# A change to a kernel

A Trainium2 kernel in Tile for eight cores. Each change is traced through the code before it is run; then its result is given, and at the end why.

## The inputs

From the reference program:

~~~python
D_MODEL = 1024
BATCH = 1
SEQ = 256
DEPTH = 2
GRID_W = 64
CTX_LEN = 256
ROPE_THETA = 10000.0
NORM_EPS = 1e-6
NEG_INF = -1e30
Q_BLOCK = 128
HEAD_DIM = 64
A_HEADS = 8
A_KV_HEADS = 2
B_HEADS = 8
B_KV_HEADS = 2
WINDOW = 128
A_Q_W = A_HEADS * HEAD_DIM
A_KV_W = A_KV_HEADS * HEAD_DIM
B_Q_W = B_HEADS * HEAD_DIM
B_KV_W = B_KV_HEADS * HEAD_DIM
EVEN_WIDTHS = (A_Q_W, A_KV_W, A_KV_W, B_Q_W, B_KV_W, B_KV_W)
EVEN_IN_W = sum(EVEN_WIDTHS)
EVEN_OUT_W = (A_HEADS + B_HEADS) * HEAD_DIM
C_HEADS = 8
C_Q_LORA = 384
C_KV_LORA = 256
C_NOPE = 128
C_ROPE = 64
C_V = 128
C_IN_W = C_Q_LORA + C_KV_LORA + C_ROPE
PEER_HEADS = 8
PEER_KEYS = 128
PEER_EXPERTS = PEER_KEYS * PEER_KEYS
PEER_KEY_DIM = 256
PEER_TOPK = 16
PEER_BLOCK = 128
N_EVEN = (DEPTH + 1) // 2
N_ODD = DEPTH // 2
kernel_name = "hybrid_gqa_swa_mla_peer_prefix_dit"
~~~

The reference program's inputs, by name, type and shape, before any split over the cores:

~~~text
x: bfloat16 [1, 256, 1024]
c: bfloat16 [1, 1024]
ctx: bfloat16 [1, 256, 1024]
c_ctx: bfloat16 [1024]
mod_w: bfloat16 [2, 1024, 6144]
mod_b: bfloat16 [2, 6144]
mix_norm: bfloat16 [2, 1024]
ffn_norm: bfloat16 [2, 1024]
even_w_in: bfloat16 [1, 1024, 1536]
even_w_out: bfloat16 [1, 1024, 1024]
a_q_norm: bfloat16 [1, 64]
a_k_norm: bfloat16 [1, 64]
b_q_norm: bfloat16 [1, 64]
b_k_norm: bfloat16 [1, 64]
b_sink: bfloat16 [1, 8]
mla_w_in: bfloat16 [1, 1024, 704]
mla_q_a_norm: bfloat16 [1, 384]
mla_kv_a_norm: bfloat16 [1, 256]
mla_w_uq: bfloat16 [1, 384, 1536]
mla_w_ukv: bfloat16 [1, 256, 2048]
mla_q_nope_norm: bfloat16 [1, 128]
mla_q_rope_norm: bfloat16 [1, 64]
mla_k_nope_norm: bfloat16 [1, 128]
mla_k_rope_norm: bfloat16 [1, 64]
mla_w_out: bfloat16 [1, 1024, 1024]
peer_w_query: bfloat16 [2, 1024, 2048]
peer_sub_keys: bfloat16 [2, 8, 2, 128, 128]
peer_u: bfloat16 [2, 16384, 1024]
peer_v: bfloat16 [2, 16384, 1024]
~~~

## The kernel

This version passes the check below. Parts that the changes do not touch are left out, as marked.

~~~python
import numpy as np
import concourse.bass as bass
from concourse import mybir
# ... lines 4 to 9 stand in the diff
F16 = mybir.dt.float16
F32 = mybir.dt.float32
U32 = mybir.dt.uint32
I32 = mybir.dt.int32
ACT = mybir.ActivationFunctionType
ALU = mybir.AluOpType
AX = mybir.AxisListType
PSUM = bass.MemoryType.PSUM
GROUPS = [list(range(8))]
ALL = ("core_a", "core_b", "hbm")
EPS = 1e-6
NEG = -1e30
def input_shard_spec():
    return {
        "mod_w": (None, None, ALL),
# ... lines 25 to 32 left out
def _rope():
    t = np.arange(256)
    row = (t // 64).astype(np.float32)
    col = (t % 64).astype(np.float32)
# ... lines 37 to 40 left out
    S = np.repeat(s, 2, axis=1)
# ... lines 42 to 51 left out
class K:
    pass
def kernel(tc, ins, outs):
    nc = tc.nc
    V, S, P, T, G = nc.vector, nc.scalar, nc.gpsimd, nc.tensor, nc.gpsimd
    sp = nc.sync
    pid = sp.partition_id()
# ... lines 59 to 73 left out
    msk = np.zeros((2, 128, 2, 256), np.float32)
    for qt in range(2):
        q = qt * 128 + np.arange(128)
        k = np.arange(256)
        msk[1, :, qt, :] = np.where(np.abs(k[None] - q[:, None]) <= 128, 0.0, NEG)
    import ml_dtypes
    d_rope = nc.inline_tensor(rope_np.reshape(256, 128), name="c_rope")
    d_ropo = nc.inline_tensor(rope_own.reshape(512, 128), name="c_ropo")
    d_pc = nc.inline_tensor(pc, name="c_pc")
    d_msk = nc.inline_tensor(msk.reshape(256, 512).astype(ml_dtypes.bfloat16), name="c_msk")
    d_idb = nc.inline_tensor(np.eye(128).astype(ml_dtypes.bfloat16), name="c_idb")
    d_idh = nc.inline_tensor(np.eye(128).astype(np.float16), name="c_idh")
# ... lines 86 to 96 stand in the diff
    ):
        def acc(shape, dt=F32):
            return pacc.tile(shape, dt, name="acc")
        def mm(shape, dt=F32):
            return pmm.tile(shape, dt, name="mm")
        def tr(shape, dt=F32):
            return ptr.tile(shape, dt, name="tr")
        fpool = tc.sbuf_pool(name="front", bufs=1, reuse_waits="tile")
        kp = fpool.__enter__()
        idb = cp.tile([128, 128], BF, name="idb")
        idh = cp.tile([128, 128], F16, name="idh")
        idf = cp.tile([128, 128], F32, name="idf")
        iota = cp.tile([128, 128], F16, name="iota")
        pcs = cp.tile([128, 32], F32, name="pcs")
        vecs = cp.tile([49, 128], BF, name="vecs")
        cc = cp.tile([16, 128], BF, name="cc")
        sp.dma_start(out=idb[:], in_=d_idb[:, :])
        sp.dma_start(out=cc[0:8, :], in_=ins["c"][0].rearrange("(k p) -> k p", p=128))
        sp.dma_start(out=cc[8:16, :], in_=ins["c_ctx"][:].rearrange("(k p) -> k p", p=128))
        sp.dma_start(out=vecs[0:16, :], in_=ins["mix_norm"][:, :].rearrange("l (k p) -> (l k) p", p=128))
        sp.dma_start(out=vecs[16:32, :], in_=ins["ffn_norm"][:, :].rearrange("l (k p) -> (l k) p", p=128))
        sp.dma_start(out=vecs[32:44, :], in_=ins["mod_b"][:, :].rearrange("l (k p) -> (l k) p", p=128))
        sp.dma_start(out=vecs[44:47, :], in_=ins["mla_q_a_norm"][:, :].rearrange("l (k p) -> (l k) p", p=128))
        sp.dma_start(out=vecs[47:49, :], in_=ins["mla_kv_a_norm"][:, :].rearrange("l (k p) -> (l k) p", p=128))
        sp.dma_start(out=idf[:], in_=d_idf[:, :])
        sp.dma_start(out=idh[:], in_=d_idh[:, :])
        modw = wp.tile([128, 8, 768], BF, name="modw", tag="tA")
        for hh in range(2):
            S.dma_start(
                out=modw[:, 4 * hh : 4 * hh + 4, :],
                in_=ins["mod_w"][0, 512 * hh : 512 * hh + 512].rearrange("(k p) n -> p k n", p=128),
            )
# ... lines 129 to 135 stand in the diff
        S_off = [(cb + (pid % 4) * 128, 0, 128), (cb + 512 + ((pid % 4) // 2) * 64, 128, 64), (cb + 640 + ((pid % 4) // 2) * 64, 192, 64)]
        for off, dst, n in S_off:
            sp.dma_start(
                out=win[:, :, dst : dst + n],
                in_=w0[:, bass.ds(off, n)].rearrange("(k p) n -> p k n", p=128),
            )
        rope = cp.tile([128, 2, 2, 64], F32, name="rope")
        sp.dma_start(out=rope[:], in_=d_rope[:, :].rearrange("(t p) (c n) -> p t c n", p=128, c=2))
        mask = cp.tile([128, 2, 256], BF, name="mask")
        sp.dma_start(out=mask[:], in_=d_msk[bass.ds((pid // 4) * 128, 128), :].rearrange("p (t k) -> p t k", t=2))
        gab = cp.tile([128, 4, 64], BF, name="gab")
        for n_, nm in enumerate(["a_q_norm", "b_q_norm", "a_k_norm", "b_k_norm"]):
            sp.dma_start(out=gab[:, n_, :], in_=ins[nm][0:1, :].to_broadcast([128, 64]))
        sink8 = cp.tile([128, 8], BF, name="sink8")
        sp.dma_start(out=sink8[:], in_=ins["b_sink"][0:1, :].to_broadcast([128, 8]))
        xo = kp.tile([64, 1024], BF, name="xo")
        sp.dma_start(out=xo[0:32, :], in_=ins["x"][0, bass.ds(pid * 32, 32), :])
        sp.dma_start(out=xo[32:64, :], in_=ins["ctx"][0, bass.ds(pid * 32, 32), :])
        sp.dma_start(out=iota[:], in_=d_iota[:, :])
        eps = cp.tile([128, 1], F32, name="eps")
# ... lines 156 to 167 stand in the diff
        V.tensor_scalar(e1[:], e1[:], 1.0, None, op0=ALU.add)
        V.reciprocal(e1[:], e1[:])
        V.tensor_tensor(e1[:], e1[:], cc[:], op=ALU.mult)
        slp = tr([128, 16])
        T.transpose(slp[:], e1[:], idf[0:16, 0:16])
        sl = cp.tile([128, 2, 2, 8], F16, name="sl")
        slv = slp[:].rearrange("p (s k) -> p s k", s=2)
        V.tensor_copy(sl[:, 0], slv)
        V.tensor_tensor(sl[:, 1], slv, sl[:, 0], op=ALU.subtract)
        vcp = tr([128, 49], BF)
        T.transpose(vcp[:], vecs[:], idb[0:49, 0:49])
        vc = cp.tile([128, 49], F32, name="vc")
        V.tensor_copy(vc[:], vcp[:])
        mixn = lambda l: vc[:, 8 * l : 8 * l + 8]
# ... lines 182 to 213 stand in the diff
        rstd(rs0[:], ss0[:], 1024, "a")
        xT = wp.tile([128, 8, 512], BF, name="xT", tag="tC")
        for k2 in range(4):
            p = tr([128, 2, 512], BF)
            for kk in range(2):
                for t in range(4):
                    k = 2 * k2 + kk
                    T.transpose(p[:, kk, t * 128 : (t + 1) * 128], xs[:, t, k * 128 : (k + 1) * 128], idb[:])
            if k2 % 2:
                V.tensor_copy(xT[:, 2 * k2 : 2 * k2 + 2, :], p[:])
            else:
                S.copy(xT[:, 2 * k2 : 2 * k2 + 2, :], p[:])
        xop = tr([128, 8, 64], BF)
        for k in range(8):
            T.transpose(xop[:, k, :], xo[:, k * 128 : (k + 1) * 128], idb[0:64, 0:64])
# ... lines 229 to 251 left out
        V.tensor_tensor(gg[:], gg[:], gt[:], op=ALU.add)
        Cg = cp.tile([128, 2, 3, 64], F32, name="Cg")
        Sg = cp.tile([128, 2, 3, 64], F32, name="Sg")
        gx = cp.tile([128, 3, 64], F32, name="gx")
# ... lines 256 to 262 left out
        snk = cp.tile([128, 2], F32, name="snk")
        sn16 = cp.tile([128, 2, 8], F32, name="sn16")
        V.tensor_tensor(sn16[:], pcs[:, 2:18].rearrange("p (h j) -> p h j", h=2), sink8[:].unsqueeze(1).to_broadcast([128, 2, 8]), op=ALU.mult)
        V.tensor_reduce(snk[:], sn16[:], axis=AX.X, op=ALU.add)
# ... lines 267 to 272 stand in the diff
            for hl in range(2):
                for k in range(8):
                    T.matmul(p[:], lhsT=hT[:, hl, k, t * 128 : (t + 1) * 128], rhs=win[:, k, :], start=(hl == 0 and k == 0), stop=(hl == 1 and k == 7))
            V.scalar_tensor_tensor(qkv[:, t, :], p[:], rs0[:, t : t + 1], swb[:, t // 2, :], op0=ALU.mult, op1=ALU.add)
        vhl = kp.tile([128, 2, 4, 64], F16, name="vhl")
        V.tensor_copy(vhl[:, 0], qkv[:, :, 192:256])
        V.tensor_tensor(vhl[:, 1], qkv[:, :, 192:256], vhl[:, 0], op=ALU.subtract)
# ... lines 280 to 282 left out
        V.tensor_reduce(ssq[:], sq[:].rearrange("p t (h d) -> p t h d", d=64), axis=AX.X, op=ALU.add)
# ... lines 284 to 293 left out
        V.tensor_tensor(r1[:, 0:2], r1[:, 0:2], r2[:], op=ALU.add)
        qn = kp.tile([128, 4, 2, 2, 64], F32, name="qn")
        V.tensor_tensor(qn[:, :, 0], r1[:, :, 0:2, :], rsq[:, :, 0:2].unsqueeze(3).to_broadcast([128, 4, 2, 64]), op=ALU.mult)
        for d in range(2):
            V.tensor_tensor(qn[:, :, 1, d, :], r1[:, :, 2, :], rsq[:, :, 2:3].to_broadcast([128, 4, 64]), op=ALU.mult)
        qkT = kp.tile([128, 2, 512], F32, name="qkT")
        for w in range(2):
            p = tr([128, 512])
            for t in range(4):
                T.transpose(p[:, t * 128 : (t + 1) * 128], qn[:, t, w].rearrange("p a b -> p (a b)"), idf[:])
            if w:
# ... lines 305 to 310 stand in the diff
            hs = slice(64 * h, 64 * h + 64)
            for qt in range(2):
                p = acc([128, 512])
                T.matmul(p[:], lhsT=qkT[hs, 0, qt * 128 : qt * 128 + 128], rhs=qkT[hs, 1, :], start=True, stop=False, skip_group_check=True)
                T.matmul(p[:, 0:256], lhsT=idb[:], rhs=mask[:, qt, :], start=False, stop=True, skip_group_check=True)
                V.reduce_max(mx[:, h, qt : qt + 1], p[:], axis=AX.X)
                sps[h, qt] = p[:]
            p = mm([128, 2, 256])
# ... lines 319 to 321 left out
            V.reduce_max(mx[:, h, 2:4], p[:], axis=AX.X)
        nm = kp.tile([128, 2, 4], F32, name="nm")
        snb = snk[:].unsqueeze(2).to_broadcast([128, 2, 4])
        V.tensor_tensor(mx[:], mx[:], snb, op=ALU.max)
        V.tensor_scalar(nm[:], mx[:], -1.0, None, op0=ALU.mult)
        es = kp.tile([128, 2, 4], F32, name="es")
# ... lines 328 to 334 stand in the diff
                S.activation(pr[:, h, qt, 0:n], sps[h, qt], ACT.Exp, bias=nm[:, h, qt : qt + 1], accum_out=zz[:, h, qt : qt + 1])
        V.tensor_tensor(zz[:], zz[:], es[:], op=ALU.add)
        V.reciprocal(zz[:], zz[:])
        pT = wp.tile([128, 2, 6, 256], F16, name="pT", tag="tA")
        for h in range(2):
            for qt in range(4):
                n = 512 if qt < 2 else 256
                V.tensor_scalar(pr[:, h, qt, 0:n], pr[:, h, qt, 0:n], zz[:, h, qt : qt + 1], None, op0=ALU.mult)
                nk = n // 128
                p = tr([128, 4, 128], F16)
                for kt in range(nk):
                    T.transpose(p[:, kt, :], pr[:, h, qt, kt * 128 : (kt + 1) * 128], idh[:])
                k0 = 0 if qt < 2 else 4
                dst = pT[:, h, k0 : k0 + nk, (qt % 2) * 128 : (qt % 2) * 128 + 128]
                if qt % 2:
                    V.tensor_copy(dst, p[:, 0:nk, :])
                else:
                    S.copy(dst, p[:, 0:nk, :])
        op = mm([128, 512])
# ... lines 354 to 362 left out
        opv = op[:].rearrange("p (s c t) -> p s c t", s=2, c=8)
        for s in range(2):
            sl_ = slice(32 * s, 32 * s + 32)
            S.copy(osd[:, :, 0, sl_], opv[:, s])
# ... lines 367 to 372 stand in the diff
            for mi in range(4):
                m = 4 * mh + mi
                for r in range(8):
                    T.matmul(p[:, mi, :], lhsT=wout[:, r, m * 128 : (m + 1) * 128], rhs=orc[:, r, :], start=(r == 0), stop=(r == 7))
            V.tensor_reduce(att[:, 4 * mh : 4 * mh + 4, :], p[:].rearrange("p m (h t) -> p m t h", h=2), axis=AX.X, op=ALU.add)
        def gated_add(dst, x, g, y, nt):
            ns = g.shape[2]
            v = lambda a: a.rearrange("p k (s t) -> p k s t", s=ns)
            tmp = st.tile([128, 8, 64], F32, name="gtmp")
            tv = tmp[:, :, 0:nt]
            V.tensor_tensor(v(tv), v(y), g.unsqueeze(3).to_broadcast([128, 8, ns, nt // ns]), op=ALU.mult)
            V.tensor_tensor(dst, x, tv, op=ALU.add)
        def norm_mod(dst, x, a, b, nt, tag):
            ns = a.shape[2]
            v = lambda q: q.rearrange("p k (s t) -> p k s t", s=ns)
            sqt = st.tile([128, 8, 64], F32, name="gtmp")
            sv = sqt[:, :, 0:nt]
            V.tensor_tensor(sv, x, x, op=ALU.mult)
            p = tr([128, 64])
            for k in range(8):
                T.matmul(p[:, 0:nt], lhsT=ones[:], rhs=sv[:, k, :], start=(k == 0), stop=(k == 7))
            rs = st.tile([128, 64], F32, name="rsn")
            rstd(rs[:, 0:nt], p[:, 0:nt], 1024, "n%d" % nt)
            V.tensor_tensor(dst, x, rs[:, 0:nt].unsqueeze(1).to_broadcast([128, 8, nt]), op=ALU.mult)
            V.tensor_tensor(v(dst), v(dst), a.unsqueeze(3).to_broadcast([128, 8, ns, nt // ns]), op=ALU.mult)
# ... lines 398 to 447 stand in the diff
                n = 0
                for hl in range(hls):
                    for k in range(8):
                        T.matmul(ps[:, 0:NT], lhsT=w.wq[:, k, p_ * 128 : (p_ + 1) * 128], rhs=h2r[:, :, hl, k, :], start=(n == 0), stop=(n == 8 * hls - 1))
                        n += 1
                qo = [qT[:, z, p_, 0:NT].rearrange("p (g s q) -> p s g q", s=8, g=ntt) for z in range(2)]
                qi = ps[:, 0:NT].rearrange("p (s g q) -> p s g q", s=8, g=ntt)
                S.copy(qo[0], qi)
                V.tensor_tensor(qo[1], qi, qo[0], op=ALU.subtract)
            sv = []
            for tt in range(ntt):
                if tt % 2 == 0:
                    ps = mm([128, 2, 2, 128])
                for p_ in range(2):
                    for hl in range(2):
                        lt = qT[:, hl, p_, 128 * tt : 128 * tt + 128]
                        T.matmul(ps[:, tt % 2, p_, :], lhsT=lt, rhs=w.kT[:, p_, :], start=(hl == 0), stop=(hl == 1))
# ... lines 465 to 479 stand in the diff
            cand = kp.tile([128, 4, NC_], F32, name="cand")
            code = kp.tile([128, 4, NC_], F32, name="code")
            for dst, src in ((cand, v16), (code, xf)):
                for a0, a1 in ((0, 1), (1, 2), (2, 3), (3, 4), (4, 5), (5, 8), (8, 16)):
                    off, n = crows[a0][1], crows[a0][2]
                    na = a1 - a0
                    V.tensor_tensor(
                        dst[:, 0:ntt, off : off + n * na].rearrange("p t (a b) -> p t a b", a=na),
                        src[:, 0:ntt, 0, a0:a1].unsqueeze(3).to_broadcast([128, ntt, na, n]),
                        src[:, 0:ntt, 1, 0:n].unsqueeze(2).to_broadcast([128, ntt, na, n]),
                        op=ALU.add,
# ... lines 491 to 493 left out
            c2 = kp.tile([128, 4, NC_], F32, name="c2")
            for tt in range(ntt):
                V.max(bv[:, tt, 0:8], cand[:, tt, :])
                V.max_index(bx[:, tt, 0:8], bv[:, tt, 0:8], cand[:, tt, :])
                V.match_replace(c2[:, tt, :], bv[:, tt, 0:8], cand[:, tt, :], -3.0e38)
                V.max(bv[:, tt, 8:16], c2[:, tt, :])
                V.max_index(bx[:, tt, 8:16], bv[:, tt, 8:16], c2[:, tt, :])
            bxf = kp.tile([128, 4, 16], F16, name="bxf")
# ... lines 502 to 511 stand in the diff
            V.tensor_scalar(cj[:, 0, 0:ntt], ci[:, 0:ntt], 7, None, op0=ALU.arith_shift_right)
            V.tensor_scalar(cj[:, 1, 0:ntt], ci[:, 0:ntt], 127, None, op0=ALU.bitwise_and)
            snd = kp.tile([128, 4, 3, 16], F16, name="snd")
            for q in range(2):
                V.tensor_copy(snd[:, 0:ntt, q, :], cj[:, q, 0:ntt])
            be = kp.tile([128, 4, 16], F32, name="be")
            bs = kp.tile([128, 4], F32, name="bs")
            V.tensor_tensor(be[:, 0:ntt], bv[:, 0:ntt], bv[:, 0:ntt, 0:1].to_broadcast([128, ntt, 16]), op=ALU.subtract)
            S.activation(be[:, 0:ntt], be[:, 0:ntt], ACT.Exp)
            V.tensor_reduce(bs[:, 0:ntt], be[:, 0:ntt], axis=AX.X, op=ALU.add)
            V.reciprocal(bs[:, 0:ntt], bs[:, 0:ntt])
            V.tensor_tensor(snd[:, 0:ntt, 2, :], be[:, 0:ntt], bs[:, 0:ntt].unsqueeze(2).to_broadcast([128, ntt, 16]), op=ALU.mult)
            rcv_ = kp.tile([16, 12, 8, 16], F16, name="rcv")
# ... lines 525 to 600 stand in the diff
        for o_, nm_, n_ in ((0, "mla_q_nope_norm", 128), (128, "mla_q_rope_norm", 64), (192, "mla_k_nope_norm", 128), (320, "mla_k_rope_norm", 64)):
            sp.dma_start(out=gm_[:, o_ : o_ + n_], in_=ins[nm_][0:1, :].to_broadcast([128, n_]))
        scl = 192.0**-0.5
        gqs = cp.tile([128, 192], F32, name="gqs")
        V.tensor_scalar(gqs[:], gm_[:, 0:192], scl, None, op0=ALU.mult)
        gks = cp.tile([128, 192], F32, name="gks")
        V.tensor_copy(gks[:], gm_[:, 192:384])
        Cq = cp.tile([128, 2, 64], F32, name="Cq")
        Sq = cp.tile([128, 2, 64], F32, name="Sq")
# ... lines 610 to 612 left out
            V.tensor_tensor(Sq[:, t, 0::2], rope[:, t, 1, 0::2], gpe[:, 1::2], op=ALU.mult)
            V.tensor_tensor(Sq[:, t, 1::2], rope[:, t, 1, 1::2], gpe[:, 0::2], op=ALU.mult)
        Co = cp.tile([64, 2, 64], F32, name="Co")
        gko = gks[0:64, 128:192]
# ... lines 617 to 622 stand in the diff
        V.tensor_copy(h3h[:], h3[:])
        pa = mm([64, 384])
        pb = mm([64, 320])
        for k in range(8):
            T.matmul(pa[:], lhsT=h3h[:, k, :], rhs=mwin[:, k, 0:384], start=(k == 0), stop=(k == 7))
        for k in range(8):
            T.matmul(pb[:], lhsT=h3h[:, k, :], rhs=mwin[:, k, 384:704], start=(k == 0), stop=(k == 7))
        ss3 = kp.tile([64, 3], F32, name="ss3")
        rs3 = kp.tile([64, 3], F32, name="rs3")
        for q, (ap, n) in enumerate(((pa[:], 384), (pb[:, 0:256], 256), (pb[:, 256:320], 64))):
            S.activation(junk[0:64, 0:n], ap, ACT.Square, accum_out=ss3[:, q : q + 1], scale=float(n) ** -0.5)
        rstd(rs3[:], ss3[:], 1, "c")
        cn = kp.tile([64, 704], F16, name="cn")
        S.activation(cn[:, 0:384], pa[:], ACT.Copy, scale=rs3[:, 0:1])
# ... lines 637 to 642 left out
        V.tensor_tensor(cn[:, 640:704], kr[:, 0], kr[:, 1], op=ALU.add)
        csd = kp.tile([128, 288], F16, name="csd")
        V.memset(csd[64:128, 224:288], 0.0)
        ps = tr([128, 288], F16)
        for k in range(3):
            T.transpose(ps[:, 32 * k : 32 * k + 32], cn[0:32, 128 * k : 128 * k + 128], idh[0:32, 0:32])
        for k in range(2):
            T.transpose(ps[:, 96 + 64 * k : 160 + 64 * k], cn[:, 384 + 128 * k : 512 + 128 * k], idh[0:64, 0:64])
        T.transpose(ps[0:64, 224:288], cn[:, 640:704], idh[0:64, 0:64])
# ... lines 652 to 659 stand in the diff
        V.tensor_copy(cka[:].rearrange("p k (r t) -> p r k t", r=8), ca[:, :, 96:224].rearrange("p r (k t) -> p r k t", k=2))
        ssm = kp.tile([128, 8], F32, name="ssm")
        rsm = kp.tile([128, 8], F32, name="rsm")
        qps, kps = [], []
        for qt in range(2):
            p = mm([128, 192])
            for k in range(3):
                T.matmul(p[:], lhsT=cqa[:, k, 128 * qt : 128 * qt + 128], rhs=wuq[:, k, :], start=(k == 0), stop=(k == 2))
            S.activation(junk[:, 0:128], p[:, 0:128], ACT.Square, accum_out=ssm[:, qt : qt + 1], scale=128.0**-0.5)
            S.activation(junk[:, 0:64], p[:, 128:192], ACT.Square, accum_out=ssm[:, 2 + qt : 3 + qt], scale=0.125)
            qps.append(p)
        for kt in range(4):
            p = acc([128, 256])
# ... lines 673 to 695 left out
        ps = tr([128, 2, 256], F16)
# ... lines 697 to 701 left out
        ps = tr([128, 512], F16)
# ... lines 703 to 709 left out
        for qt in range(2):
# ... lines 711 to 714 left out
            S.activation(pr1[:, qt], p[:], ACT.Exp, bias=m8[:, qt : qt + 1], accum_out=z8[:, qt : qt + 1])
            V.reciprocal(z8[:, qt : qt + 1], z8[:, qt : qt + 1])
            V.tensor_scalar(pr1[:, qt], pr1[:, qt], z8[:, qt : qt + 1], None, op0=ALU.mult)
            ps = tr([128, 4, 128], F16)
            for kt in range(4):
                T.transpose(ps[:, kt], pr1[:, qt, 128 * kt : 128 * kt + 128], idh[:])
            if qt:
                V.tensor_copy(pT1[:, :, 128 * qt : 128 * qt + 128], ps[:])
            else:
                S.copy(pT1[:, :, 128 * qt : 128 * qt + 128], ps[:])
        p = mm([128, 256])
        for kt in range(4):
            T.matmul(p[:], lhsT=vt1[:, kt], rhs=pT1[:, kt], start=(kt == 0), stop=(kt == 3))
        os1 = kp.tile([128, 8, 32], F16, name="os1")
# ... lines 729 to 734 stand in the diff
                T.matmul(p[:, m, :], lhsT=mwo[:, r, m * 128 : (m + 1) * 128], rhs=or1[:, r, :], start=(r == 0), stop=(r == 7))
        lat = lambda g: g[:, :, 0:1]
# ... lines 737 to 746 stand in the diff
        for mh in range(2):
            p = mm([32, 512])
# ... lines 749 to 754 stand in the diff
~~~

## The check

Each version is built for the chip and then run in the instruction-level simulator with its race detector on. The run must end, and the outputs must be finite and agree with the reference within bounds. A version can fail by a data race, a semaphore race, a deadlock, NaN or inf, wrong values, a read of memory that it has not written, or a refusal by the build. The simulator fills memory that was never written with NaN and refuses most reads of bytes that still belong to an earlier tile. Tile gives a tile its slot at its first write; tiles of one tag take their slots in the order in which the code first writes them, while other ready work may be reordered; a deadlock over slots is found when the kernel is built.

## Change 1, to the kernel above

~~~diff
--- before.py
+++ after.py
@@ -4,6 +4,7 @@
 from concourse.kernels.custom_comms.mesh import (
     tile_mesh_allgather_device,
     tile_mesh_alltoall_device,
+    tile_mesh_einops_device,
     tile_mesh_reducescatter_device,
 )
 BF = mybir.dt.bfloat16
@@ -86,11 +87,12 @@
     d_idf = nc.inline_tensor(np.eye(128).astype(np.float32), name="c_idf")
     d_iota = nc.inline_tensor(np.tile(np.arange(128), (128, 1)).astype(np.float16), name="c_iota")
     crows, NC_ = _cand()
+    d_io8 = nc.inline_tensor(np.tile(np.repeat(np.arange(128), 8), (128, 1)).astype(np.float16), name="c_io8")
     with (
         tc.sbuf_pool(name="const", bufs=1) as cp,
         tc.sbuf_pool(name="wts", bufs=1) as wp,
         tc.sbuf_pool(name="state", bufs=1) as st,
-        tc.sbuf_pool(name="ust", bufs=2) as up,
+        tc.sbuf_pool(name="ust", bufs=9) as up,
         tc.psum_pool(name="pacc", bufs=4) as pacc,
         tc.psum_pool(name="pmm", bufs=2) as pmm,
         tc.psum_pool(name="ptr", bufs=2) as ptr,
@@ -129,7 +131,7 @@
         xs = wp.tile([128, 4, 1024], BF, name="xs", tag="tD")
         sp.dma_start(out=xs[:, 0:2, :], in_=ins["x"][0].rearrange("(t p) d -> p t d", p=128))
         sp.dma_start(out=xs[:, 2:4, :], in_=ins["ctx"][0].rearrange("(t p) d -> p t d", p=128))
-        sp.dma_start(out=pcs[:], in_=d_pc[bass.ds(pid, 1), :].partition_broadcast(128) if False else d_pc[bass.ds(pid, 1), :].to_broadcast([128, 32]))
+        sp.dma_start(out=pcs[:], in_=d_pc[bass.ds(pid, 1), :].to_broadcast([128, 32]))
         win = kp.tile([128, 8, 256], BF, name="win")
         cb = (pid // 4) * 768
         w0 = ins["even_w_in"][0]
@@ -156,12 +158,18 @@
         V.memset(eps[:], EPS)
         ones = cp.tile([128, 128], F32, name="ones")
         V.memset(ones[:], 1.0)
+        nhalf = cp.tile([128, 64], F32, name="nhalf")
+        V.memset(nhalf[:], -0.5)
         def rstd(dst, ss, n, tag):
             sh = list(ss.shape)
             t = st.tile(sh, F32, name="ln_" + tag)
-            p = sh[0]
-            S.activation(t[:], ss, ACT.Ln, bias=eps[0:p, :], scale=1.0 / n)
-            S.activation(dst, t[:], ACT.Exp, scale=-0.5)
+            V.tensor_scalar(t[:], ss, 1.0 / n, EPS, op0=ALU.mult, op1=ALU.add)
+            e = nhalf[0 : sh[0], :]
+            if len(sh) == 3:
+                e = e[:, 0 : sh[1] * sh[2]].rearrange("p (a b) -> p a b", a=sh[1])
+            else:
+                e = e[:, 0 : sh[1]]
+            G.tensor_tensor(dst, t[:], e, op=ALU.pow)
         e1 = cp.tile([16, 128], F32, name="e1")
         V.tensor_scalar(e1[:], cc[:], -1.0, 80.0, op0=ALU.mult, op1=ALU.min)
         S.activation(e1[:], e1[:], ACT.Exp)
@@ -182,32 +190,72 @@
         ffnn = lambda l: vc[:, 16 + 8 * l : 24 + 8 * l]
         def bc(ap, shape):
             return ap.to_broadcast(shape)
-        def mods(l):
+        def mods_local(l, mw):
             ps = tr([128, 6, 4])
             for b in range(6):
                 for k in range(8):
-                    T.matmul(ps[:, b, :], lhsT=modw[:, k, b * 128 : (b + 1) * 128], rhs=sl[:, :, :, k].rearrange("p a b -> p (a b)"), start=(k == 0), stop=(k == 7))
+                    T.matmul(ps[:, b, :], lhsT=mw[:, k, b * 128 : (b + 1) * 128], rhs=sl[:, :, :, k].rearrange("p a b -> p (a b)"), start=(k == 0), stop=(k == 7))
             ms = cp.tile([128, 6, 2], F32, name="ms%d" % l)
             V.tensor_reduce(ms[:], ps[:].rearrange("p b (h s) -> p b s h", h=2), axis=AX.X, op=ALU.add)
             V.tensor_tensor(ms[:], ms[:], vc[:, 32 + 6 * l : 38 + 6 * l].unsqueeze(2).to_broadcast([128, 6, 2]), op=ALU.add)
-            ma = cp.tile([128, 8, 12], F32, name="ma%d" % l)
-            tile_mesh_allgather_device(tc, ma[:], ms[:].rearrange("p a b -> p (a b)"), "R p f -> S p R f", replica_groups=GROUPS)
-            m = ma[:].rearrange("p r (b s) -> p (r b) s", s=2)
+            return ms
+        def mods_all(l, ma, E):
+            m = ma.rearrange("p r (b s) -> p (r b) s", s=2)
             am = cp.tile([128, 8, 2], F32, name="am%d" % l)
             af = cp.tile([128, 8, 2], F32, name="af%d" % l)
-            V.tensor_scalar(am[:], m[:, 8:16, :], 1.0, None, op0=ALU.add)
-            V.tensor_tensor(am[:], am[:], mixn(l).unsqueeze(2).to_broadcast([128, 8, 2]), op=ALU.mult)
-            V.tensor_scalar(af[:], m[:, 32:40, :], 1.0, None, op0=ALU.add)
-            V.tensor_tensor(af[:], af[:], ffnn(l).unsqueeze(2).to_broadcast([128, 8, 2]), op=ALU.mult)
+            E.tensor_scalar(am[:], m[:, 8:16, :], 1.0, None, op0=ALU.add)
+            E.tensor_tensor(am[:], am[:], mixn(l).unsqueeze(2).to_broadcast([128, 8, 2]), op=ALU.mult)
+            E.tensor_scalar(af[:], m[:, 32:40, :], 1.0, None, op0=ALU.add)
+            E.tensor_tensor(af[:], af[:], ffnn(l).unsqueeze(2).to_broadcast([128, 8, 2]), op=ALU.mult)
             o = K()
             o.am, o.af, o.sm, o.gm, o.sf, o.gf = am[:], af[:], m[:, 0:8, :], m[:, 16:24, :], m[:, 24:32, :], m[:, 40:48, :]
             return o
-        m0 = mods(0)
-        S.dma_start(out=(modw1 := wp.tile([128, 8, 768], BF, name="modw1", tag="tB"))[:], in_=ins["mod_w"][1].rearrange("(k p) n -> p k n", p=128))
-        modw = modw1
-        m1 = mods(1)
+        ms0 = mods_local(0, modw)
+        ma0 = cp.tile([128, 8, 12], F32, name="ma0")
+        tile_mesh_allgather_device(tc, ma0[:], ms0[:].rearrange("p a b -> p (a b)"), "R p f -> S p R f", replica_groups=GROUPS)
+        m0 = mods_all(0, ma0[:], V)
+        def load_u(l, gate):
+            raws = []
+            for i2 in range(8):
+                u = up.tile([128, 2, 1024], BF, name="u")
+                if gate is not None and i2 == 0:
+                    V.tensor_copy(u[0:1, 0, 0:1], gate)
+                sp.dma_start(out=u[:], in_=ins["peer_u"][l, 256 * i2 : 256 * i2 + 256].rearrange("(i j) d -> j i d", j=128))
+                raws.append(u)
+            return raws
+        def trans_u(u, vec):
+            ut = up.tile([128, 2, 8, 128], BF, name="u")
+            for ii in range(2):
+                p = tr([128, 8, 128], BF)
+                for k in range(8):
+                    T.transpose(p[:, k, :], u[:, ii, k * 128 : (k + 1) * 128], idb[:])
+                if vec and ii:
+                    V.tensor_copy(ut[:, ii], p[:])
+                else:
+                    S.copy(ut[:, ii], p[:])
+            return ut
+        def load_v(l, mg):
+            v = wp.tile([128, 16, 512], BF, name="v%d" % mg)
+            for i4 in range(2):
+                sp.dma_start(out=v[:, 8 * i4 : 8 * i4 + 8, :], in_=ins["peer_v"][l, 1024 * i4 : 1024 * i4 + 1024, 512 * mg : 512 * mg + 512].rearrange("(i j) d -> j i d", j=128))
+            return v
+        def load_q(l):
+            wq = wp.tile([128, 8, 256], BF, name="wq")
+            sp.dma_start(out=wq[:], in_=ins["peer_w_query"][l].rearrange("(k p) n -> p k n", p=128))
+            sk = wp.tile([128, 2, 128], BF, name="sk")
+            sp.dma_start(out=sk[:], in_=ins["peer_sub_keys"][l, 0].rearrange("a n k -> n a k"))
+            return wq, sk
+        def trans_q(sk):
+            kT = wp.tile([128, 2, 128], BF, name="kT")
+            p = tr([128, 2, 128], BF)
+            for a in range(2):
+                T.transpose(p[:, a, :], sk[:, a, :], idb[:])
+            V.tensor_copy(kT[:], p[:])
+            return kT
+        raw0 = load_u(0, ma0[0:1, 0, 0:1])
+        uts0 = []
         ss0 = kp.tile([128, 4], F32, name="ss0")
-        junk = cp.tile([128, 1024], BF, name="junk")
+        junk = kp.tile([128, 1024], BF, name="junk")
         for t in range(4):
             S.activation(junk[:], xs[:, t, :], ACT.Square, accum_out=ss0[:, t : t + 1])
         rs0 = kp.tile([128, 4], F32, name="rs0")
@@ -267,6 +315,12 @@
         V.tensor_tensor(snk[:], snk[:], pcs[:, 18:20], op=ALU.add)
         wout = wp.tile([128, 8, 1024], BF, name="wout", tag="tC")
         sp.dma_start(out=wout[:], in_=ins["even_w_out"][0].rearrange("(r p) n -> p r n", p=128))
+        modw1 = wp.tile([128, 8, 768], BF, name="modw1", tag="tD")
+        sp.dma_start(out=modw1[:], in_=ins["mod_w"][1].rearrange("(k p) n -> p k n", p=128))
+        io8 = cp.tile([128, 128, 8], F16, name="io8")
+        sp.dma_start(out=io8[:], in_=d_io8[:, :].rearrange("p (a b) -> p a b", b=8))
+        wq0, sk0 = load_q(0)
+        vv0 = [load_v(0, mg) for mg in range(2)]
         qkv = kp.tile([128, 4, 256], F32, name="qkv")
         for t in range(4):
             p = mm([128, 256])
@@ -305,6 +359,8 @@
                 V.tensor_copy(qkT[:, w, :], p[:])
             else:
                 S.copy(qkT[:, w, :], p[:])
+        for c in range(4):
+            uts0.append(trans_u(raw0[c], False))
         mx = kp.tile([128, 2, 4], F32, name="mx")
         sps = {}
         for h in range(2):
@@ -328,7 +384,7 @@
         V.tensor_tensor(es[:], snb, mx[:], op=ALU.subtract)
         S.activation(es[:], es[:], ACT.Exp)
         zz = kp.tile([128, 2, 4], F32, name="zz")
-        pr = wp.tile([128, 2, 4, 512], F16, name="pr", tag="tB")
+        pr = wp.tile([128, 2, 4, 512], F16, name="pr", tag="tB0")
         for h in range(2):
             for qt in range(4):
                 n = 512 if qt < 2 else 256
@@ -367,6 +423,10 @@
             V.tensor_tensor(osd[:, :, 1, sl_], opv[:, s], osd[:, :, 0, sl_], op=ALU.subtract)
         orc = kp.tile([128, 8, 128], F16, name="orc")
         tile_mesh_alltoall_device(tc, orc[:], osd[:].rearrange("p c h t -> p c (h t)"), replica_groups=GROUPS)
+        ms1 = mods_local(1, modw1)
+        kT0 = trans_q(sk0)
+        for c in range(4, 8):
+            uts0.append(trans_u(raw0[c], True))
         att = st.tile([128, 8, 64], F32, name="att", tag="h2")
         for mh in range(2):
             p = mm([128, 4, 128])
@@ -398,50 +458,29 @@
             V.tensor_tensor(v(dst), v(dst), b.unsqueeze(3).to_broadcast([128, 8, ns, nt // ns]), op=ALU.add)
         x1 = st.tile([128, 8, 64], F32, name="x1")
         gated_add(x1[:], xst[:], m0.gm, att[:], 64)
-        def load_peer(l):
-            o = K()
-            o.wq = wp.tile([128, 8, 256], BF, name="wq")
-            sp.dma_start(out=o.wq[:], in_=ins["peer_w_query"][l].rearrange("(k p) n -> p k n", p=128))
-            sk = wp.tile([128, 2, 128], BF, name="sk")
-            sp.dma_start(out=sk[:], in_=ins["peer_sub_keys"][l, 0].rearrange("a n k -> n a k"))
-            o.kT = wp.tile([128, 2, 128], BF, name="kT")
-            p = tr([128, 2, 128], BF)
-            for a in range(2):
-                T.transpose(p[:, a, :], sk[:, a, :], idb[:])
-            V.tensor_copy(o.kT[:], p[:])
-            o.uT = wp.tile([128, 16, 8, 128], BF, name="uT")
-            o.v = wp.tile([128, 16, 1024], BF, name="vv")
-            for i2 in range(8):
-                u = up.tile([128, 2, 1024], BF, name="u")
-                sp.dma_start(out=u[:], in_=ins["peer_u"][l, 256 * i2 : 256 * i2 + 256].rearrange("(i j) d -> j i d", j=128))
-                for ii in range(2):
-                    p = tr([128, 8, 128], BF)
-                    for k in range(8):
-                        T.transpose(p[:, k, :], u[:, ii, k * 128 : (k + 1) * 128], idb[:])
-                    if ii:
-                        V.tensor_copy(o.uT[:, 2 * i2 + ii], p[:])
-                    else:
-                        S.copy(o.uT[:, 2 * i2 + ii], p[:])
-            for i4 in range(4):
-                sp.dma_start(out=o.v[:, 4 * i4 : 4 * i4 + 4, :], in_=ins["peer_v"][l, 512 * i4 : 512 * i4 + 512].rearrange("(i j) d -> j i d", j=128))
-            return o
         def peer(l, w, h2, nt, hls):
             with tc.sbuf_pool(name="peer%d" % l, bufs=1, reuse_waits="tile") as kp:
                 return peer_(kp, l, w, h2, nt, hls)
         def peer_(kp, l, w, h2, nt, hls):
             NT = 8 * nt
             ntt = nt // 16
-            nb = max(1, ntt // 2)
-            h2s = kp.tile([128, 2, 8, 64], F16, name="h2s")
-            h2f = h2s[:].rearrange("p a b c -> p (a b c)")[:, 0 : hls * 8 * nt]
-            h2v = h2f.rearrange("p (a k t) -> p a k t", a=hls, k=8)
+            np_ = nt // 32
+            nx = 24 if l == 0 else 0
+            h2s = kp.tile([128, 1024 + 24], F16, name="h2s")
+            nh = hls * 8 * nt
+            h2f = h2s[:, 0 : nh + nx]
+            h2v = h2s[:, 0:nh].rearrange("p (a k t) -> p a k t", a=hls, k=8)
             V.tensor_copy(h2v[:, 0], h2)
             if hls == 2:
                 V.tensor_tensor(h2v[:, 1], h2, h2v[:, 0], op=ALU.subtract)
-            h2a_ = wp.tile([128, 8, 1024], F16, name="h2a", tag="tD")
-            h2a = h2a_[:].rearrange("p a b -> p (a b)")[:, 0 : 8 * hls * 8 * nt].rearrange("p (r f) -> p r f", r=8)
+            if l == 0:
+                V.tensor_copy(h2s[:, nh : nh + 24].bitcast(F32), ms1[:].rearrange("p a b -> p (a b)"))
+            h2a_ = wp.tile([128, 8 * 1048], F16, name="h2a", tag="tD")
+            h2a = h2a_[:, 0 : 8 * (nh + nx)].rearrange("p (r f) -> p r f", r=8)
             tile_mesh_allgather_device(tc, h2a, h2f, "R p f -> S p R f", replica_groups=GROUPS)
-            h2r = h2a.rearrange("p r (a k t) -> p r a k t", a=hls, k=8)
+            h2r = h2a[:, :, 0:nh].rearrange("p r (a k t) -> p r a k t", a=hls, k=8)
+            if l == 0:
+                G.tensor_copy(ma1[:], h2a[:, :, nh : nh + 24].bitcast(F32))
             qT = kp.tile([128, 2, 2, 512], F16, name="qTp")
             for p_ in range(2):
                 ps = mm([128, 512])
@@ -465,15 +504,15 @@
                     sv.append(ps[:, tt % 2, p_, :])
             v16 = kp.tile([128, 4, 2, 16], F32, name="v16")
             x16 = kp.tile([128, 4, 2, 16], U32, name="x16")
-            s2 = kp.tile([128, 8, 128], F32, name="s2")
             for tt in range(ntt):
                 for p_ in range(2):
                     r = 2 * tt + p_
                     V.max(v16[:, tt, p_, 0:8], sv[r])
                     V.max_index(x16[:, tt, p_, 0:8], v16[:, tt, p_, 0:8], sv[r])
-                    V.match_replace(s2[:, r, :], v16[:, tt, p_, 0:8], sv[r], -3.0e38)
-                    V.max(v16[:, tt, p_, 8:16], s2[:, r, :])
-                    V.max_index(x16[:, tt, p_, 8:16], v16[:, tt, p_, 8:16], s2[:, r, :])
+                    s2 = kp.tile([128, 128], F32, name="s2", bufs=2)
+                    V.match_replace(s2[:], v16[:, tt, p_, 0:8], sv[r], -3.0e38)
+                    V.max(v16[:, tt, p_, 8:16], s2[:])
+                    V.max_index(x16[:, tt, p_, 8:16], v16[:, tt, p_, 8:16], s2[:])
             xf = kp.tile([128, 4, 2, 16], F32, name="xf")
             V.tensor_copy(xf[:, 0:ntt], x16[:, 0:ntt])
             V.tensor_scalar(xf[:, 0:ntt, 0, :], xf[:, 0:ntt, 0, :], 128.0, None, op0=ALU.mult)
@@ -502,10 +541,11 @@
             V.tensor_copy(bxf[:, 0:ntt], bx[:, 0:ntt])
             cd = kp.tile([128, 4, 16], F32, name="cd")
             for tt in range(ntt):
-                eq = kp.tile([128, 16, NC_], F32, name="eq", bufs=2)
-                V.tensor_tensor(eq[:], iota[:, 0:NC_].unsqueeze(1).to_broadcast([128, 16, NC_]), bxf[:, tt, :].unsqueeze(2).to_broadcast([128, 16, NC_]), op=ALU.is_equal)
-                V.tensor_tensor(eq[:], eq[:], code[:, tt, :].unsqueeze(1).to_broadcast([128, 16, NC_]), op=ALU.mult)
-                V.tensor_reduce(cd[:, tt, :], eq[:], axis=AX.X, op=ALU.add)
+                eq = kp.tile([128, NC_, 16], F16, name="eq", bufs=2)
+                ex = kp.tile([128, NC_, 16], F32, name="ex", bufs=2)
+                V.tensor_tensor(eq[:].rearrange("p c (a b) -> p c a b", a=2), io8[:, 0:NC_, :].unsqueeze(2).to_broadcast([128, NC_, 2, 8]), bxf[:, tt, :].rearrange("p (a b) -> p a b", a=2).unsqueeze(1).to_broadcast([128, NC_, 2, 8]), op=ALU.is_equal)
+                G.tensor_tensor(ex[:], eq[:], code[:, tt, :].unsqueeze(2).to_broadcast([128, NC_, 16]), op=ALU.mult)
+                V.tensor_reduce(cd[:, tt, :], ex[:].rearrange("p c k -> p k c"), axis=AX.X, op=ALU.add)
             ci = kp.tile([128, 4, 16], I32, name="ci")
             cj = kp.tile([128, 2, 4, 16], I32, name="cj")
             V.tensor_copy(ci[:, 0:ntt], cd[:, 0:ntt])
@@ -525,76 +565,90 @@
             rcv = rcv_[:, 0 : 3 * ntt]
             from concourse.kernels.custom_comms.mesh import tile_mesh_einops_device
             tile_mesh_einops_device(tc, rcv, snd[:, 0:ntt].rearrange("p t x k -> p (t x) k"), rearrange="R (S q) a k -> S q a R k", sizes={"S": 8}, replica_groups=GROUPS)
-            ijg = kp.tile([128, 3, 64], F32, name="ijg")
+            ijg = kp.tile([128, 3, 64], F16, name="ijg")
             ps = tr([128, 3, 64], F16)
             for x in range(3):
                 for tt in range(ntt):
                     T.transpose(ps[:, x, tt * 16 : tt * 16 + 16], rcv[:, 3 * tt + x].rearrange("q r k -> q (r k)"), idh[0:16, 0:16])
             V.tensor_copy(ijg[:, :, 0:nt], ps[:, :, 0:nt])
-            gs_ = wp.tile([128, 8, 1024], F16, name="gs", tag="tB")
-            gs = gs_[:].rearrange("p a b -> p (a b)")[:, 0 : 128 * nt].rearrange("p (s f) -> p s f", s=8)
-            gsv = gs.rearrange("p s (i t) -> p s i t", i=16)
-            for t4 in range(nt // 4):
-                p0 = kp.tile([128, 4, 128], F16, name="p0", bufs=2)
-                p1 = kp.tile([128, 4, 128], F16, name="p1", bufs=2)
-                for q in range(4):
-                    t = 4 * t4 + q
-                    V.tensor_scalar(p0[:, q, :], iota[:], ijg[:, 0, t : t + 1], None, op0=ALU.is_equal)
-                    V.tensor_scalar(p1[:, q, :], iota[:], ijg[:, 1, t : t + 1], ijg[:, 2, t : t + 1], op0=ALU.is_equal, op1=ALU.mult)
-                ps = mm([128, 4, 128])
-                for q in range(4):
-                    T.matmul(ps[:, q, :], lhsT=p1[:, q, :], rhs=p0[:, q, :], start=True, stop=True)
-                S.copy(gsv[:, :, :, 4 * t4 : 4 * t4 + 4], ps[:].rearrange("p q (s i) -> p s i q", s=8))
-            gr_ = wp.tile([128, 8, 1024], F16, name="gr", tag="tC")
-            gr = gr_[:].rearrange("p a b -> p (a b)")[:, 0 : 128 * nt].rearrange("p (s f) -> p s f", s=8)
-            tile_mesh_alltoall_device(tc, gr, gs, replica_groups=GROUPS)
-            grv = gr.rearrange("p r (i t) -> p i r t", i=16)
+            grv = []
+            gr_ = wp.tile([128, np_, 8, 512], F16, name="gr", tag="tC")
+            for pt in range(np_):
+                gs = wp.tile([128, 8, 512], F16, name="gs", tag="tB%d" % pt)
+                gsv = gs[:].rearrange("p s (i t) -> p s i t", i=16)
+                for g in range(4):
+                    t0 = 32 * pt + 8 * g
+                    p0 = kp.tile([128, 128, 8], F16, name="p0", bufs=2)
+                    p1 = kp.tile([128, 128, 8], F16, name="p1", bufs=2)
+                    col = lambda x, a, n: ijg[:, x, t0 + a : t0 + a + n].unsqueeze(1).to_broadcast([128, 128, n])
+                    V.tensor_tensor(p1[:], io8[:], col(1, 0, 8), op=ALU.is_equal)
+                    (G if g == 1 else V).tensor_tensor(p1[:], p1[:], col(2, 0, 8), op=ALU.mult)
+                    V.tensor_tensor(p0[:], io8[:], col(0, 0, 8), op=ALU.is_equal)
+                    for q4 in range(2):
+                        ps = mm([128, 4, 128])
+                        for q in range(4):
+                            T.matmul(ps[:, q, :], lhsT=p1[:, :, 4 * q4 + q], rhs=p0[:, :, 4 * q4 + q], start=True, stop=True)
+                        S.copy(gsv[:, :, :, 8 * g + 4 * q4 : 8 * g + 4 * q4 + 4], ps[:].rearrange("p q (s i) -> p s i q", s=8))
+                gr = gr_[:, pt]
+                tile_mesh_alltoall_device(tc, gr, gs[:], replica_groups=GROUPS)
+                grv.append(gr.rearrange("p r (i t) -> p i r t", i=16))
             A = wp.tile([128, 16, 512], BF, name="A", tag="tA")
             for i in range(16):
                 ps = acc([128, 512])
                 for k in range(8):
-                    T.matmul(ps[:, 0:NT], lhsT=w.uT[:, i, k, :], rhs=h2r[:, :, 0, k, :], start=(k == 0), stop=(k == 7))
+                    T.matmul(ps[:, 0:NT], lhsT=w.uts[i // 2][:, i % 2, k, :], rhs=h2r[:, :, 0, k, :], start=(k == 0), stop=(k == 7))
                 S.activation(A[:, i, 0:NT], ps[:, 0:NT], ACT.Gelu)
-            for i in range(16):
-                av = A[:, i, 0:NT].rearrange("p (r t) -> p r t", r=8)
-                V.tensor_tensor(av, av, grv[:, i], op=ALU.mult)
-            ys_ = wp.tile([128, 8, 512], F16, name="ys", tag="tB")
-            ys = ys_[:].rearrange("p a b -> p (a b)")[:, 0 : 64 * nt].rearrange("p (s f) -> p s f", s=8)
-            ysv = ys.rearrange("p s (m t) -> p s m t", m=8)
-            for mh in range(2):
-                pss = [acc([128, 512]) for _ in range(4)]
+            av = lambda i, pt: A[:, i, 0:NT].rearrange("p (r t) -> p r t", r=8)[:, :, 32 * pt : 32 * pt + 32]
+            for pt in range(np_):
                 for i in range(16):
+                    V.tensor_tensor(av(i, pt), av(i, pt), grv[pt][:, i], op=ALU.mult)
+            nx_ = K()
+            if l == 0:
+                nx_.mwin = wp.tile([128, 8, 704], BF, name="mwin", tag="tD")
+                V.tensor_copy(nx_.mwin[0:1, 0, 0:1], grv[np_ - 1][0:1, 0, 0, 0:1])
+                sp.dma_start(out=nx_.mwin[:], in_=ins["mla_w_in"][0].rearrange("(k p) n -> p k n", p=128))
+                nx_.wuq = wp.tile([128, 3, 192], BF, name="wuq")
+                sp.dma_start(out=nx_.wuq[:], in_=ins["mla_w_uq"][0].rearrange("(k p) n -> p k n", p=128))
+                nx_.wukv = wp.tile([128, 2, 256], BF, name="wukv")
+                sp.dma_start(out=nx_.wukv[:], in_=ins["mla_w_ukv"][0].rearrange("(k p) n -> p k n", p=128))
+                nx_.raw1 = load_u(1, None)
+                nx_.w1 = K()
+                nx_.w1.wq, nx_.sk1 = load_q(1)
+                nx_.mwo = wp.tile([128, 8, 1024], BF, name="mwo", tag="tC")
+                sp.dma_start(out=nx_.mwo[:], in_=ins["mla_w_out"][0].rearrange("(r p) n -> p r n", p=128))
+            yr = st.tile([128, 2, 4, nt], F16, name="yr%d" % l)
+            for mg in range(2):
+                ys = wp.tile([128, 8, 4, nt], F16, name="ys", tag="tB%d" % mg)
+                for pt in range(np_):
+                    pss = [acc([128, 256]) for _ in range(4)]
+                    for i in range(16):
+                        for mi in range(4):
+                            T.matmul(pss[mi][:], lhsT=w.v[mg][:, i, mi * 128 : (mi + 1) * 128], rhs=av(i, pt), start=(i == 0), stop=(i == 15))
                     for mi in range(4):
-                        m = 4 * mh + mi
-                        T.matmul(pss[mi][:, 0:NT], lhsT=w.v[:, i, m * 128 : (m + 1) * 128], rhs=A[:, i, 0:NT], start=(i == 0), stop=(i == 15))
-                for mi in range(4):
-                    m = 4 * mh + mi
-                    src = pss[mi][:, 0:NT].rearrange("p (s t) -> p s t", s=8)
-                    if mi % 2:
-                        V.tensor_copy(ysv[:, :, m, :], src)
-                    else:
-                        S.copy(ysv[:, :, m, :], src)
-            yr_ = st.tile([128, 512], F16, name="yr")
-            yr = yr_[:, 0 : 8 * nt]
-            tile_mesh_reducescatter_device(tc, yr, ys, "R p S f -> S p f", replica_groups=GROUPS, op=ALU.add)
-            return yr.rearrange("p (m t) -> p m t", m=8)
-        w0_ = load_peer(0)
+                        dst = ys[:, :, mi, 32 * pt : 32 * pt + 32]
+                        src = pss[mi][:].rearrange("p (s t) -> p s t", s=8)
+                        if mi % 2:
+                            V.tensor_copy(dst, src)
+                        else:
+                            S.copy(dst, src)
+                if l == 0 and mg == 0:
+                    nx_.w1.v = [load_v(1, 0)]
+                tile_mesh_reducescatter_device(tc, yr[:, mg].rearrange("p a b -> p (a b)"), ys[:].rearrange("p s a b -> p s (a b)"), "R p S f -> S p f", replica_groups=GROUPS, op=ALU.add)
+            return yr[:].rearrange("p g m t -> p (g m) t"), nx_
         h2 = st.tile([128, 8, 64], F32, name="h2")
         norm_mod(h2[:], x1[:], m0.af, m0.sf, 64, "f0")
         fpool.__exit__(None, None, None)
-        y0 = peer(0, w0_, h2[:], 64, 2)
+        w0_ = K()
+        w0_.wq, w0_.kT, w0_.uts, w0_.v = wq0, kT0, uts0, vv0
+        ma1 = cp.tile([128, 8, 12], F32, name="ma1")
+        y0, mw = peer(0, w0_, h2[:], 64, 2)
+        m1 = mods_all(1, ma1[:], G)
         x2 = st.tile([128, 8, 64], F32, name="x2", tag="xst")
         gated_add(x2[:], x1[:], m0.gf, y0, 64)
         mpool = tc.sbuf_pool(name="mla", bufs=1, reuse_waits="tile")
         kp = mpool.__enter__()
-        mwin = wp.tile([128, 8, 704], BF, name="mwin", tag="tD")
-        sp.dma_start(out=mwin[:], in_=ins["mla_w_in"][0].rearrange("(k p) n -> p k n", p=128))
-        wuq = wp.tile([128, 3, 192], BF, name="wuq")
-        sp.dma_start(out=wuq[:], in_=ins["mla_w_uq"][0].rearrange("(k p) n -> p k n", p=128))
-        wukv = wp.tile([128, 2, 256], BF, name="wukv")
-        sp.dma_start(out=wukv[:], in_=ins["mla_w_ukv"][0].rearrange("(k p) n -> p k n", p=128))
-        mwo = wp.tile([128, 8, 1024], BF, name="wout", tag="tC")
-        sp.dma_start(out=mwo[:], in_=ins["mla_w_out"][0].rearrange("(r p) n -> p r n", p=128))
+        mwin, wuq, wukv, mwo, raw1, w1_ = mw.mwin, mw.wuq, mw.wukv, mw.mwo, mw.raw1, mw.w1
+        w1_.kT = trans_q(mw.sk1)
         ropo = cp.tile([64, 2, 64], F32, name="ropo")
         sp.dma_start(out=ropo[:], in_=d_ropo[bass.ds(pid * 64, 64), :].rearrange("p (c n) -> p c n", c=2))
         gm_ = cp.tile([128, 384], BF, name="gmla")
@@ -617,6 +671,7 @@
         V.tensor_tensor(Co[:, 0], ropo[:, 0, :], gko, op=ALU.mult)
         V.tensor_tensor(Co[:, 1, 0::2], ropo[:, 1, 0::2], gko[:, 1::2], op=ALU.mult)
         V.tensor_tensor(Co[:, 1, 1::2], ropo[:, 1, 1::2], gko[:, 0::2], op=ALU.mult)
+        junk = kp.tile([128, 384], BF, name="junk")
         h3 = st.tile([128, 8, 64], F32, name="h2")
         norm_mod(h3[:], x2[:], m1.am, m1.sm, 64, "m1")
         h3h = kp.tile([128, 8, 64], F16, name="h3h")
@@ -652,8 +707,10 @@
         V.tensor_tensor(csd[:, 0:96].rearrange("p (k t) -> p k t", k=3), ps[:, 0:96].rearrange("p (k t) -> p k t", k=3), vc[:, 44:47].unsqueeze(2).to_broadcast([128, 3, 32]), op=ALU.mult)
         V.tensor_tensor(csd[:, 96:224].rearrange("p (k t) -> p k t", k=2), ps[:, 96:224].rearrange("p (k t) -> p k t", k=2), vc[:, 47:49].unsqueeze(2).to_broadcast([128, 2, 64]), op=ALU.mult)
         S.copy(csd[0:64, 224:288], ps[0:64, 224:288])
+        w1_.uts = [trans_u(raw1[c], True) for c in range(4)]
         ca = kp.tile([128, 8, 288], F16, name="ca")
         tile_mesh_allgather_device(tc, ca[:], csd[:], "R p f -> S p R f", replica_groups=GROUPS)
+        w1_.v.append(load_v(1, 1))
         cqa = kp.tile([128, 3, 256], F16, name="cqa")
         V.tensor_copy(cqa[:].rearrange("p k (r t) -> p r k t", r=8), ca[:, :, 0:96].rearrange("p r (k t) -> p r k t", k=3))
         cka = kp.tile([128, 2, 512], F16, name="cka")
@@ -729,6 +786,7 @@
         V.tensor_copy(os1[:], p[:].rearrange("p (s t) -> p s t", s=8))
         or1 = kp.tile([128, 8, 32], F16, name="or1")
         tile_mesh_alltoall_device(tc, or1[:], os1[:], replica_groups=GROUPS)
+        w1_.uts += [trans_u(raw1[c], True) for c in range(4, 8)]
         p = mm([128, 8, 32])
         for m in range(8):
             for r in range(8):
@@ -737,10 +795,9 @@
         x3 = st.tile([128, 8, 32], F32, name="x3")
         gated_add(x3[:], x2[:, :, 0:32], lat(m1.gm), p[:], 32)
         mpool.__exit__(None, None, None)
-        w1_ = load_peer(1)
         h4 = st.tile([128, 8, 32], F32, name="h4", tag="h2")
         norm_mod(h4[:], x3[:], lat(m1.af), lat(m1.sf), 32, "f1")
-        y1 = peer(1, w1_, h4[:], 32, 1)
+        y1, _ = peer(1, w1_, h4[:], 32, 1)
         x4 = st.tile([128, 8, 32], F32, name="x4")
         gated_add(x4[:], x3[:], lat(m1.gf), y1, 32)
         xf_ = st.tile([32, 1024], BF, name="xfin")
@@ -749,6 +806,6 @@
             for mi in range(4):
                 T.transpose(p[:, mi * 128 : (mi + 1) * 128], x4[:, 4 * mh + mi, :], idf[:])
             V.tensor_copy(xf_[:, 512 * mh : 512 * mh + 512], p[:])
-        xg = wp.tile([32, 8, 1024], BF, name="xg", tag="tB")
+        xg = wp.tile([32, 8, 1024], BF, name="xg", tag="tA")
         tile_mesh_allgather_device(tc, xg[:], xf_[:], "R p f -> S p R f", replica_groups=GROUPS)
         sp.dma_start(out=out[0].rearrange("(r p) d -> p r d", r=8), in_=xg[:])
~~~

### Trace

1. The diff in order:
   - Import of `tile_mesh_einops_device`; table `d_io8` [128,1024] F16; pool `ust` goes to `bufs=9`; `pcs` load simplified.
   - `nhalf`; `rstd` becomes a Vector affine and a GpSimd `pow`.
   - `mods` split into `mods_local` and `mods_all`; the layer 1 gather is dropped; helpers `load_u`, `trans_u`, `load_v`, `load_q`, `trans_q`; `junk` moves to the front pool.
   - `modw1` to tag tD; `io8`, `wq0`, `vv0` early; `pr` to tB0; transposes `uts0` in two halves; `ms1`, `kT0`.
   - `peer_`: 24 extra columns carry `ms1`; `s2`, `eq`, `p0`, `p1` reshaped, `ex` new, `ijg` now F16; routing split by `pt`; output split by `mg`; layer 1 prefetch; `yr`.
   - MLA: `junk`, `uts`, second `load_v`, new sources of `mwin` and others; `xg` to tA.

2. Slots of tag `u` (9 slots, 2·1024·2 = 4096 bytes each). Order of first writes: eight `raw0`, eight `uts0`, eight `raw1`, eight layer 1 `uts`. First trip: raws fill slots 0 to 7 and `uts0[0]` takes slot 8. `uts0[1]` needs a slot; `raw0[0]` has finished its 16 transposes, so slot 0 returns. Middle: `uts0[4]` takes the slot of `raw0[3]`. Last: `uts0[7]` takes that of `raw0[6]`, and `raw0[7]` leaves one free. `raw1[0]` takes the free one; the rest need `uts0` released, by `lhsT=w.uts[i // 2][:, i % 2, k, :]`, which stands before `load_u(1, None)`. After that eight raws and one free slot remain. Does any release need a later tile of the tag? Each needs only transposes or matmuls already traced, so no cycle.

3. The gate `V.tensor_copy(u[0:1, 0, 0:1], gate)` writes one element before the DMA fills the tile. Both are writes to one tile and Tile orders them. The other seven raws follow in tag order. `ma0` comes from the gather traced above.

4. Tag tD: `xs`, `modw1` 12288 bytes, `h2a` 8·1048·2 = 16768, `mwin` 11264. `modw1` waits for the transposes and squares of `xs`; `h2a` waits for `ms1 = mods_local(1, modw1)`, traced before the peer; `mwin` follows the readers of `h2a`, which are the copy to `ma1`, the queries and the `A` matmuls. Tag tC: `xT`, `wout`, `gr_`, `mwo`, `gr_`; the last reader of `grv` is the gate copy into `mwin`, ahead of `mwo`'s DMA. Tags tB0 and tB1: `pr`, `gs`, `ys`, all sequential. Tag tA ends in `xg`, after `A`'s last matmul. Could the sync queue block itself? `mwin`, `raw1`, `mwo` and `load_v(1, 0)` wait on TensorE, Vector and GpSimd work and on the earlier all-to-alls; none needs a transfer queued behind it.

5. `rstd`: t = ss/n + EPS, then t^(-0.5), equal to the old Exp of −0.5 Ln. GpSimd cannot reach PSUM, as the Trainium skill's PSUM page states. In `norm_mod`, `ss` is PSUM, but it is read by `V.tensor_scalar`; `t`, `nhalf` and `dst` are SBUF. Width: at most 64 columns are taken; shapes [128,4], [64,3], [128,64] and the 3-D one [128,4,h] all fit. Whether `pow` is accepted on GpSimd the Trainium skill does not say.

6. Extra columns: `nh` = 2·8·64 = 1024, so `h2s` is 1048 wide, fully used at l = 0. `h2s[:, nh : nh + 24].bitcast(F32)` is 12 floats at byte 2048, aligned; `ms1` holds 6·2 = 12. Received rows step 2096 bytes, a multiple of 4, so `h2a[:, :, nh : nh + 24]` reads as [128,8,12], the shape of `ma1`. `ma1` is bound before `peer` runs, and the GpSimd copy is SBUF to SBUF. Could F16 views of float halves be altered by the gather? Its body is not printed; a gather moves bytes and no cast is asked for. At l = 1, `nx` = 0 and `nh` = 256, so neither copy runs.

7. Code lookup: `eq[p,c,k]` compares `io8[p,c,b] = c` with `bxf[p,k]`; k = 8a+b, and both views are [128,NC_,2,8]. The product with `code` goes to F32 `ex`, so codes to 16383 stay exact. The reduce over c leaves 16. `s2` rotates two tiles, each read before its successor's reuse.

8. Routing, `pt`=0, g=0: t0 = 0; `p1[:, c, n]` = (c == j_n)·w_n, `p0[:, c, n]` = (c == i_n). Matmul q4=0, q=0 takes column 0 of each, 128 by 128, into 512 bytes of a 2 KiB bank. Middle g=1: the GpSimd multiply is in place on SBUF and ordered after the Vector op that writes `p1` and before the matmuls that read it. Last at l=0, `pt`=1, g=3: t0 = 56, tokens 56 to 63; gs columns 8·3 to 31. F16 `ijg` holds integers below 128 and weights that were F16 already, so nothing is lost. At l=1 `np_` = 1.

9. Product: `A` free index is r·64 + t; `av(i, pt)` takes t in 32pt to 32pt+31 for each r, giving [128,8,32], matching `grv[pt][:, i]`. Output matmuls use four `acc` tiles of 256 floats, one bank each, each group alone in its bank, so `start` clears no neighbour's bits. `dst` takes those 32 tokens, and both `pt` fill `ys` (nt = 64) before its reduce-scatter. Does `yr` keep feature order? m = 4·mg + mi, and "p (g m) t" restores 0 to 7.

10. `v0` and `v1` are 16384 bytes each. `load_v(1, 0)` overwrites `v0` after the mg=0 matmuls; `load_v(1, 1)` stands in MLA, after mg=1. `wq` and `sk` are reloaded after the query matmuls and `trans_q(sk0)`; `kT` is rewritten after peer 0. `w1_` receives `wq`, `kT`, `v` and `uts` before `peer(1, ...)`.

11. PSUM pools: 4+2+2 banks, unchanged. The new `tr` users take at most 8·128·2 = 2048 bytes and drain at once by a copy. Does one sit inside a held pair of `tr` tiles? Before the MLA transposes, `S.copy(csd[0:64, 224:288], ...)` has read `ps`; elsewhere none is held.

12. `junk` lives in the front pool, then anew in MLA as 384 wide, where the printed widths are 384, 256, 128 and 64. No printed use falls between. Other uses may stand in left-out lines.

13. Space: `ust` grows 28672 and `uT` takes away 32768; `v` equals the old `vv`; tB splits evenly; tD grows 384. With NC_ near 50 the peer pool gains about 4 KiB (p0/p1 +4096, eq/ex +3200, s2 −3072). `io8` and `nhalf` roughly replace `junk` in the constants. Net growth is about 1 to 2 KiB; the total cannot be formed from the printed lines.

14. Weighing: no fault followed to a failure. The riskiest new access is the reuse of tag `u` by raw and transposed tiles, closed by nine slots and by the `A` matmuls standing before `load_u(1, None)`. Remaining doubt lies in `pow` on GpSimd, the bit-carried floats and the space. The forecast is that the version passes.

Verdict before the run: it passes the check (chance of passing: 77 in 100).

### Result

The version produced NaN or inf.

~~~text
concourse.bass_interp.WorkerFailure: Worker process crashed during simulation: 1 (exit code 1), 3 (exit code 1), 7 (exit code 1)
Worker 1 raised bass_rust.NonfiniteError: h2s_1014 has 39 nan elements, 0.029073234732824426%
(The other workers' errors are in this exception's `raised`, and on stderr.)
~~~

## Trying a fix

The message counts 39 NaN in `h2s`; at 0.029073 percent that is 134144 elements, 128·1048, the full width of layer 0. `h2s` is F16, and change 1 writes `ms1` into its last 24 columns through `h2s[:, nh : nh + 24].bitcast(F32)`. Each float becomes two F16 patterns. The 1536 low halves hold mantissa bits, which have five ones in the F16 exponent field about once in 32: near 48 patterns, nearly all NaN. The floats are sound, but as F16 they are not finite. A repair has to carry `ms1` in finite F16 values. The same 24 columns hold twelve rounded values and twelve remainders, as `h2v` already does for `h2`; the receiver adds them. The unpacking line is the only other printed bitcast and changes with it.

~~~diff
--- before.py
+++ after.py
@@ -475,5 +475,7 @@
                 V.tensor_tensor(h2v[:, 1], h2, h2v[:, 0], op=ALU.subtract)
             if l == 0:
-                V.tensor_copy(h2s[:, nh : nh + 24].bitcast(F32), ms1[:].rearrange("p a b -> p (a b)"))
+                msf = ms1[:].rearrange("p a b -> p (a b)")
+                V.tensor_copy(h2s[:, nh : nh + 12], msf)
+                V.tensor_tensor(h2s[:, nh + 12 : nh + 24], msf, h2s[:, nh : nh + 12], op=ALU.subtract)
             h2a_ = wp.tile([128, 8 * 1048], F16, name="h2a", tag="tD")
             h2a = h2a_[:, 0 : 8 * (nh + nx)].rearrange("p (r f) -> p r f", r=8)
@@ -481,5 +483,5 @@
             h2r = h2a[:, :, 0:nh].rearrange("p r (a k t) -> p r a k t", a=hls, k=8)
             if l == 0:
-                G.tensor_copy(ma1[:], h2a[:, :, nh : nh + 24].bitcast(F32))
+                G.tensor_tensor(ma1[:], h2a[:, :, nh : nh + 12], h2a[:, :, nh + 12 : nh + 24], op=ALU.add)
             qT = kp.tile([128, 2, 2, 512], F16, name="qTp")
             for p_ in range(2):
~~~

Every column of `h2s` is now an ordinary F16 number, so no pattern in it or in `h2a` reads as NaN. High part plus remainder keeps about 22 bits of `ms1`, enough for modulation values of moderate size. Widths, slots and the gather stay as they were, so space is unchanged. The remaining risk is a later fault that the early stop hid: the split exchanges, the prefetches or the values of the new routing. Chance of passing: 83 in 100.

The patched version passed the check.

The run confirms that the bit-carried floats were the fault, and no second one showed; the patched version was not run on a chip. The patch cures it: `h2s` now holds only F16 numbers, and both hunks belong together. It gives up the exact float32 bits of `ms1`. Declaring `h2s` and `h2a` as F32, with F16 views for the queries, would keep them; no run tested that. So finite F16 values are one repair and not the only one, against the try's words "has to carry". What the patch removes is what the check objects to; the packed bits themselves were not shown to arrive wrong.

## Why change 1 failed

The deciding rule, that a read through an F16 view is tested for finiteness as F16, comes from the message, since its percentage is of the whole F16 tile. The instruction is not named; the gather's read of `h2f` is the likely place. High halves fit a NaN pattern only for enormous floats. Before the change `ms` and `ma` were F32 tiles with a gather of their own, so no float was viewed as F16.

On a chip only the checker objects: both `bitcast(F32)` ends treat the bits as floats and the gather asks for no cast (not run).

The trace in hindsight. Step 6 stood at the right line. It asked "Could F16 views of float halves be altered by the gather?" and closed with "a gather moves bytes and no cast is asked for". That answers whether the floats survive, which is not what failed. It assumed without checking that bits nobody uses as F16 values are never tested as F16 values.

The printed code gave the rest: `h2f = h2s[:, 0 : nh + nx]` hands the 24 columns to the gather as F16, and the check lists NaN or inf among its failures. With so many arbitrary low halves, a NaN on some core was almost sure. The step's sizes were right: byte 2048, a row step of 2096 bytes, 12 floats.

Step 14 listed "the bit-carried floats" as a doubt but ranked the reuse of tag `u` above it. The `u` slots and the `pow` on GpSimd, also doubted, are the same in the patched version, which passed in the simulator.

To carry over. When a change packs float32 bits into an F16 tile through `bitcast`, read each half as an F16: arbitrary low halves give NaN about once in 32, and a finiteness check objects when the halves are read as F16, even if only bytes move.
